# A change to a kernel

A Trainium2 kernel in raw Bass. Each change is traced through the code before it is run; then its result is given, and at the end why.

## The inputs

From the reference program:

~~~python
D_MODEL = 2048
BATCH = 1
SEQ = 256
DEPTH = 2
CHUNK = 64
N_MIXERS = 2
N_RET_LAYERS = (DEPTH + 1) // 2
N_SSD_LAYERS = DEPTH // 2
RMS_EPS = 1e-6
RET_HEAD_DK = 256
RET_HEADS = D_MODEL // RET_HEAD_DK
RET_QK = RET_HEADS * RET_HEAD_DK
RET_HEAD_DV = 2 * RET_HEAD_DK
RET_V = RET_HEADS * RET_HEAD_DV
RET_IN = 2 * RET_QK + 2 * RET_V
ROPE_BASE = 10000.0
GN_EPS = 1e-5
SSD_EXPAND = 2
SSD_D_INNER = SSD_EXPAND * D_MODEL
SSD_HEADDIM = 64
SSD_HEADS = SSD_D_INNER // SSD_HEADDIM
SSD_GROUPS = 8
SSD_HEADS_PER_GROUP = SSD_HEADS // SSD_GROUPS
SSD_STATE = 128
SSD_CONV_W = 4
SSD_CONV_DIM = SSD_D_INNER + 2 * SSD_GROUPS * SSD_STATE
SSD_IN = SSD_D_INNER + SSD_CONV_DIM + SSD_HEADS
SSD_NORM_GROUPS = SSD_GROUPS
D_FF = 4 * D_MODEL
kernel_name = "hybrid_retention_ssd_sandwich_trunk"
_drawn_inputs = setup_inputs
def setup_inputs(seed: int = 0) -> dict:
    key = jax.random.key(seed)
    ks = jax.random.split(key, 20)
    f32 = jnp.float32
    def nrm(k, shape, scale):
        return jax.random.normal(k, shape, f32) * scale
    def gain(k, shape):
        return 1.0 + 0.05 * jax.random.normal(k, shape, f32)
    x = jax.random.normal(ks[0], (BATCH, SEQ, D_MODEL), f32)
    norm_mix_pre = gain(ks[1], (DEPTH, D_MODEL))
    norm_mix_post = gain(ks[2], (DEPTH, D_MODEL))
    norm_ffn_pre = gain(ks[3], (DEPTH, D_MODEL))
    norm_ffn_post = gain(ks[4], (DEPTH, D_MODEL))
    ret_w_in = nrm(ks[5], (N_RET_LAYERS, D_MODEL, RET_IN), D_MODEL ** -0.5)
    ret_gn_w = gain(ks[6], (N_RET_LAYERS, RET_V))
    ret_w_out = nrm(ks[7], (N_RET_LAYERS, RET_V, D_MODEL), RET_V ** -0.5)
    ssd_w_in = nrm(ks[8], (N_SSD_LAYERS, D_MODEL, SSD_IN), D_MODEL ** -0.5)
    ssd_conv_w = nrm(ks[9], (N_SSD_LAYERS, SSD_CONV_W, SSD_CONV_DIM), SSD_CONV_W ** -0.5)
    ssd_conv_b = nrm(ks[10], (N_SSD_LAYERS, SSD_CONV_DIM), 0.02)
    dt0 = jnp.exp(jax.random.uniform(ks[11], (N_SSD_LAYERS, SSD_HEADS), f32,
                                     math.log(1e-3), math.log(1e-1)))
    ssd_dt_bias = dt0 + jnp.log(-jnp.expm1(-dt0))
    ssd_a_log = jnp.log(jax.random.uniform(ks[12], (N_SSD_LAYERS, SSD_HEADS), f32, 1.0, 16.0))
    ssd_d = gain(ks[13], (N_SSD_LAYERS, SSD_HEADS))
    ssd_norm_w = gain(ks[14], (N_SSD_LAYERS, SSD_D_INNER))
    ssd_w_out = nrm(ks[15], (N_SSD_LAYERS, SSD_D_INNER, D_MODEL), SSD_D_INNER ** -0.5)
    mlp_w_up = nrm(ks[16], (DEPTH, D_MODEL, D_FF), D_MODEL ** -0.5)
    mlp_w_down = nrm(ks[17], (DEPTH, D_FF, D_MODEL), D_FF ** -0.5)
    return {"x": x,
            "norm_mix_pre": norm_mix_pre, "norm_mix_post": norm_mix_post,
            "norm_ffn_pre": norm_ffn_pre, "norm_ffn_post": norm_ffn_post,
            "ret_w_in": ret_w_in, "ret_gn_w": ret_gn_w, "ret_w_out": ret_w_out,
            "ssd_w_in": ssd_w_in, "ssd_conv_w": ssd_conv_w, "ssd_conv_b": ssd_conv_b,
            "ssd_dt_bias": ssd_dt_bias, "ssd_a_log": ssd_a_log, "ssd_d": ssd_d,
            "ssd_norm_w": ssd_norm_w, "ssd_w_out": ssd_w_out,
            "mlp_w_up": mlp_w_up, "mlp_w_down": mlp_w_down}
def setup_inputs(seed=0):
    import zlib
    import numpy as np
    out = dict(_drawn_inputs(seed))
    spreads = {}
    factors = {'ssd_conv_b': 4.194, 'ssd_d': 3.108}
    for name, (base, spread) in spreads.items():
        noise = np.random.default_rng([zlib.crc32(name.encode()), seed]).standard_normal(out[name].shape)
        drawn = base * np.exp(spread * noise) if base else spread * noise
        out[name] = __import__('jax').numpy.asarray(drawn.astype(out[name].dtype))
    for name, factor in factors.items():
        out[name] = (out[name] * factor).astype(out[name].dtype)
    return out
~~~

## The kernel

This version passes the check below. Parts that the changes do not touch are left out, as marked.

~~~python
from contextlib import ExitStack
import numpy as np
import concourse.bass as bass
from concourse import mybir
ALU = mybir.AluOpType
ACT = mybir.ActivationFunctionType
AX_X = mybir.AxisListType.X
F32 = mybir.dt.float32
F32R = mybir.dt.float32r
BF16 = mybir.dt.bfloat16
P = 128
SEQ = 256
T = SEQ // P
D = 2048
KT = D // P
NB = 512
# ... lines 17 to 21 left out
NBANK = 4
DECAY_CHUNK = 64
HEADS = 8
DK = 256
DV = 512
PAIRS = HEADS // 2
INNER = 4096
GROUPS = 8
SHEADS = 64
HPG = SHEADS // GROUPS
HD = 64
TAPS = 4
CONV_KT = 48
FF_GROUPS = 4
RMS_EPS = 1e-6
# ... lines 37 to 50 stand in the diff
        self.full = turns * NBANK + (static + 1)
        self.turn = turns + static // NBANK
        self.static, self.turns = static, turns
    def __add__(self, n):
# ... lines 55 to 60 stand in the diff
    def next(self):
        self.n += 1
        return self.base + self.n
    def loop(self, i, per):
        self.start, self.per = self.base + self.n, per
        self.base, self.n = i * per + self.start, 0
    def end(self, times):
        assert self.n == self.per, (self.n, self.per)
        self.base, self.n = self.start + times * self.per, 0
def hybrid_trunk(nc, x, norm_mix_pre, norm_mix_post, norm_ffn_pre, norm_ffn_post, ret_w_in, ret_gn_w,
                 ret_w_out, ssd_w_in, ssd_conv_w, ssd_conv_b, ssd_dt_bias, ssd_a_log, ssd_d, ssd_norm_w,
                 ssd_w_out, mlp_w_up, mlp_w_down, rot_cos, rot_sin, ret_decay, masks, out):
    with ExitStack() as ctx:
        def sb(name, shape, dt=F32):
            return ctx.enter_context(nc.sbuf_tensor(name, shape, dt))
        def sem(name):
            return ctx.enter_context(nc.semaphore(name))
# ... lines 78 to 85 left out
        cols = sb("cols", [P, NCOLS])
        mask = sb("mask", [P, 3, P])
        ident, upto, after = mask[:, 0, :], mask[:, 1, :], mask[:, 2, :]
# ... lines 89 to 91 left out
        rstd = sb("rstd", [P, 8, T])
# ... lines 93 to 125 left out
        rows = part(10752, 4, P)
        acc = part(0, T, D)
        mw = part(4096, T, D)
        zt = part(8192, 2, 2, NB)
        wpost = part(10240, D)
# ... lines 131 to 154 left out
        gemm = ctx.enter_context(nc.psum_tensor("gemm", [P, 2, T, NB], F32))
        banks = ctx.enter_context(nc.psum_tensor("banks", [P, NBANK, NB], F32))
        raw_full = [sem(f"raw_full{i}") for i in range(RAW)]
        hi_ready, lo_ready, chunk_done = sem("hi_ready"), sem("lo_ready"), sem("chunk_done")
        drained = [sem(f"drained{i}") for i in range(2)]
# ... lines 160 to 169 stand in the diff
        head_rstd_ready, y_scaled = sem("head_rstd_ready"), sem("y_scaled")
        rms_cols_ready, ht_lo_ready = sem("rms_cols_ready"), sem("ht_lo_ready")
        conv_done = sem("conv_done")
        squared, acc_zero, mw_ready = sem("squared"), sem("acc_zero"), sem("mw_ready")
        dtw_hi_ready, dtw_lo_ready = sem("dtw_hi_ready"), sem("dtw_lo_ready")
        dt_abs, dt_exp, a_exp, da_ready = sem("dt_abs"), sem("dt_exp"), sem("a_exp"), sem("da_ready")
        woff_ready, conv_silu, bcg_ready = sem("woff_ready"), sem("conv_silu"), sem("bcg_ready")
        da_masked, m_done, x_ready, gated = sem("da_masked"), sem("m_done"), sem("x_ready"), sem("gated")
# ... lines 178 to 183 stand in the diff
        w_so_v = ssd_w_out[0].rearrange("(k p) n -> p k n", p=P)
        w_up_v = [mlp_w_up[i].rearrange("(k p) n -> p k n", p=P) for i in range(2)]
        w_dn_v = [mlp_w_down[i].rearrange("(k p) n -> p k n", p=P) for i in range(2)]
        block = ctx.enter_context(nc.Block())
        @block.sync
        def _(sp):
            def load_unit(u, w, kt0, col):
                for c in range(CH):
                    free = u * CH + (c - RAW + 1)
                    if not isinstance(free, int) or free > 0:
                        sp.wait_ge(lo_ready, free)
                    sp.dma_start(w_raw[:, c % RAW, :, :],
                                 w[:, bass.ds(kt0 + CK * c, CK), bass.ds(col, NB)]
                                 ).then_inc(raw_full[c % RAW], 16)
            def load_pair(p):
                u = p * 6 + U_RET
                load_unit(u, w_in_v, 0, p * 512)
                if not isinstance(p, int):
                    f = Fill(F_RET + 3, (p - 1) * 3)
                    sp.wait_ge(consumed[f.bank], f.turn + 1)
# ... lines 204 to 210 left out
            def load_out(u0, w):
                for b in range(4):
                    for half in range(2):
                        load_unit(u0 + 2 * b + half, w, KT * half, NB * b)
            def load_mlp(u0, layer):
                with sp.Fori(0, FF_GROUPS) as g:
                    for j in range(4):
# ... lines 218 to 223 stand in the diff
                             ).then_inc(x_full[i], 16)
            load_pair(0)
            with sp.Fori(1, PAIRS) as p:
# ... lines 227 to 229 left out
            for k, col in enumerate((8192, 8704, 9216, 9728)):
                load_unit(U_SSD + k, w_si_v, 0, col)
            with sp.Fori(1, GROUPS + 1) as g1:
                load_unit(g1 * 2 + (U_SSD + 2), w_si_v, 0, g1 * NB + (INNER - NB))
                load_unit(g1 * 2 + (U_SSD + 3), w_si_v, 0, g1 * NB + (-NB))
# ... lines 235 to 241 stand in the diff
        @block.tensor
        def _(pe):
            def chunk(u, c, hi, lo, kt0, par, start, stop):
# ... lines 245 to 269 left out
            def unit(u, par, turn, hi=ut_hi, lo=ut_lo, kt0=0, start=True, stop=True, turned=False, before={}, after_={}):
                if start and (not isinstance(turn, int) or turn > 0):
                    pe.wait_ge(drained[par], turn * 4)
# ... lines 273 to 283 left out
            def free(f):
                if not isinstance(f.turn, int) or f.turn > 0:
                    pe.wait_ge(consumed[f.bank], f.turn)
            def turn_to_channels(f, src):
                free(f)
                for kk in range(2):
                    for t in range(T):
                        at = SEQ * kk + P * t
                        tr = pe.transpose(banks[:, f.bank, at:at + P], src(t, kk), ident)
                tr.then_inc(bank_full, 1)
            def norm_fill(phase, j):
# ... lines 295 to 310 stand in the diff
            def rms_fill(f, n, src):
                pe.wait_ge(rms_cols_ready, n)
                free(f)
# ... lines 314 to 325 stand in the diff
                    g = f + (2 * hh + mt)
                    free(g)
                    w = SEQ - P * mt
                    for k in range(2):
                        s_ = pe.matmul(banks[:, g.bank, 0:w], kt_[:, hh, k, P * mt:P * (mt + 1)],
                                       qt[:, hh, k, P * mt:SEQ], start=(k == 0), stop=(k == 1))
                    s_.then_inc(bank_full, 1)
            def values(p, fs, f, hh):
                for mt in range(T):
                    g = fs + (2 * hh + mt)
                    pe.wait_ge(consumed[g.bank], g.turn + 1)
                pe.wait_ge(drained[hh], (p * 3 + (B_RET + 1)) * 4 + 4)
                for t in range(T):
# ... lines 339 to 344 left out
                    v_.then_inc(bank_full, 1)
# ... lines 346 to 352 left out
            def pair_rest(p):
                u, b = p * 6 + U_RET, p * 3 + B_RET
                unit_t(u + 1, 1, b, after_={1: [lambda: rms_fill(Fill(F_ROW0), 1, rms_cols0)]} if isinstance(p, int) else {})
                unit(u + 2, 0, b + 1)
                unit(u + 3, 1, b + 1, after_={3: [lambda: scores(p, pair_fill(p, 0), 0)],
                                              5: [lambda: scores(p, pair_fill(p, 0), 1)]})
                unit(u + 4, 0, b + 2)
                unit(u + 5, 1, b + 2, after_={1: [lambda: values(p, pair_fill(p, 0), pair_fill(p, 4), 0)],
# ... lines 361 to 367 stand in the diff
                pair_rest(p)
            def yt_wait(f):
                return [lambda: pe.wait_ge(consumed[f.bank], f.turn + 1)]
            def out_projection(u0, b0, tail0, tail1, waits0, waits1):
# ... lines 372 to 410 left out
            def dt_back():
# ... lines 412 to 415 left out
                for t in range(T):
                    tr = pe.transpose(banks[:, f.bank, SHEADS * t:SHEADS * (t + 1)],
                                      dt_t[0:SHEADS, P * t:P * (t + 1)], ident[0:SHEADS, 0:SHEADS])
                tr.then_inc(bank_full, 1)
            def decay_sums():
# ... lines 421 to 437 left out
            def back_fills(g, f):
                pe.wait_ge(conv_silu, g * 2 + 10)
                for t in range(T):
# ... lines 441 to 444 left out
                    b_.then_inc(bank_full, 1)
            def group_y(g, f):
                pe.wait_ge(x_ready, g * 5 + 3)
                pe.wait_ge(m_done, g * 4 + 4)
                for t in range(T):
# ... lines 450 to 454 left out
                    y_.then_inc(bank_full, 1)
                free(f + 2)
                pe.matmul(banks[:, (f + 2).bank, :], cb[:, 1, :], xoff, start=True, stop=True
                          ).then_inc(bank_full, 1)
            def group_out(g, f):
                pe.wait_ge(group_scaled, g * 2 + 2)
                for i in range(2):
# ... lines 462 to 468 stand in the diff
                4: [lambda: group_cb(0, Fill(F_G0)), lambda: group_seg(0, Fill(F_G0 + 1), 0)],
                5: [lambda: group_seg(0, Fill(F_G0 + 1), 1)],
                6: [lambda: group_seg(0, Fill(F_G0 + 1), 2)],
                7: [lambda: group_seg(0, Fill(F_G0 + 1), 3)]})
            unit(U_SSD + 5, 1, B_SSD + 2, after_={6: [lambda: back_fills(0, Fill(F_G0 + 5))]})
            with pe.Fori(1, GROUPS) as g:
                def gf(idx):
                    return Fill(F_G1 + idx, (g - 1) * 3)
                unit_t(g * 2 + (U_SSD + 4), 0, g + (B_SSD + 2), after_={
                    2: [lambda: group_y(g - 1, gf(0))],
                    4: [lambda: group_cb(g, gf(3)), lambda: group_seg(g, gf(4), 0)],
                    5: [lambda: group_seg(g, gf(4), 1)],
# ... lines 481 to 491 stand in the diff
        @block.scalar
        def _(act):
            def slot(u, c):
# ... lines 495 to 508 left out
            def block_done(u):
                act.wait_ge(chunk_done, u * CH + CH)
            def split_fill(f, dst, k, col, ready):
                act.wait_ge(bank_full, f.full)
                if col is None:
                    act.activation(dst[:, bass.ds(k, 2), :].rearrange("p a b -> p (a b)"), banks[:, f.bank, :], ACT.Copy
                                   ).then_inc(ready, 1)
# ... lines 516 to 519 left out
                s_.then_inc(ready, 1)
            def square(src, t, total, n):
                if not isinstance(n, int) or n >= T:
                    act.wait_ge(squares_done, n - (T - 1))
                act.activation(junk[:, t, :], src, ACT.Square, accum_out=total).then_inc(squares_done, 1)
            def norm_hi(phase, j):
                split_fill(Fill(F_PHASE[phase] + j), ut_hi, 2 * j, COL_PRE[phase] + 2 * j, ut_hi_ready)
            def squares(phase, b):
# ... lines 528 to 534 stand in the diff
            def root(k):
                act.wait_ge(var_ready, k + 1)
                act.activation(std[:, k, :], var[:, k, :], ACT.Sqrt).then_inc(std_ready, 1)
# ... lines 538 to 546 stand in the diff
                for c, fs in more.items():
                    at[c] = list(fs) + at.get(c, [])
                unit(u, at)
            for i, (src, n) in enumerate((
                    (norm_mix_pre.rearrange("l (k c) -> (l k) c", c=P), 32),
                    (norm_ffn_pre.rearrange("l (k c) -> (l k) c", c=P), 32),
                    (ret_gn_w.rearrange("l (k c) -> (l k) c", c=P), 32),
# ... lines 554 to 565 stand in the diff
                act.dma_start(dst, src.to_broadcast([P, SHEADS])
                              ).then_inc(ssdc_full, 16)
            def load_wpost(src, f_or_u):
                act.wait_ge(chunk_done, f_or_u * CH)
# ... lines 570 to 576 stand in the diff
                block_done(u)
                act.wait_ge(rstd_ready, k + 1)
                for t in range(T):
                    act.activation(dst[:, t, :], gemm[:, par, t, :], func, scale=rstd[:, k, t:t + 1]
                                   ).then_inc(drained[par], 2)
# ... lines 582 to 607 left out
            def out_projection(u0, k, post, tail0, tail1):
                for b in range(4):
                    at = dict(tail0) if b == 0 else {0: [lambda b=b: square_block(u0 + 2 * b - 1, (b - 1) % 2, k, b - 1)]}
                    unit(u0 + 2 * b, at)
                    at = dict(tail1) if b == 0 else {}
# ... lines 613 to 617 left out
            def mlp(phase, u0, post):
                def hidden(g, j):
                    block_done(g * 8 + (u0 + j))
                    for i in range(2):
                        act.activation(zt[:, j % 2, i, :], gemm[:, j % 2, i, :], ACT.Relu).then_inc(drained[j % 2], 2)
# ... lines 623 to 627 left out
                def rest(g, last):
                    u = g * 8 + u0
                    for j in range(1, 5):
                        unit(u + j, {0: [lambda j=j: hidden(g, j - 1)], 2: [lambda j=j: hidden_hi(g, j - 1)]})
# ... lines 632 to 639 stand in the diff
                b_last = b0 + 4 * (FF_GROUPS - 1) + 2
                first_unit(phase, u0)
                with act.Fori(0, FF_GROUPS - 1) as g:
                    rest(g, False)
                    unit(g * 8 + (u0 + 8))
# ... lines 645 to 657 left out
            def exp_a():
                act.wait_ge(ssdc_full, 48)
# ... lines 660 to 680 left out
            def group_root(g):
                act.wait_ge(group_var_ready, g + 1)
                act.activation(group_std[:, :], group_var[:, :], ACT.Sqrt).then_inc(group_std_ready, 1)
            def group_hi(g, f):
                for i in range(2):
                    split_fill(f + i, yt_hi, g * 4 + 2 * i, g * 4 + (COL_SN + 2 * i), yt_hi_ready)
# ... lines 687 to 705 left out
            def x_silu(g):
                return {3 + 2 * i: [lambda i=i: conv_out(g * 2 + 8, i, conv[:, 2 * i:2 * i + 2, :])] for i in range(2)}
            unit(U_SSD + 5, merged({0: [lambda: exp_seg(Fill(F_G0 + 1), 3)]}, x_silu(0)))
            with act.Fori(1, GROUPS) as g:
                def gf(idx):
                    return Fill(F_G1 + idx, (g - 1) * 3)
                u = g * 2 + (U_SSD + 4)
                unit(u, {0: [lambda: evacuate_block(u - 1, 1, sz, ACT.Silu, 4)],
                         5: [lambda: exp_seg(gf(4), 0)], 6: [lambda: exp_seg(gf(4), 1)],
# ... lines 715 to 725 stand in the diff
        def _(dve):
            steps = Steps()
# ... lines 728 to 739 left out
            def block_done(u):
                dve.wait_ge(chunk_done, u * CH + CH)
            def split_fill(f, hi, lo, k, col, ready, n):
                dve.wait_ge(ready, n)
                if col is None:
                    dve.tensor_tensor(lo[:, k:k + 2, :].rearrange("p a b -> p (a b)"), banks[:, f.bank, :],
                                      hi[:, k:k + 2, :].rearrange("p a b -> p (a b)").bitcast(F32),
                                      ALU.subtract).then_inc(consumed[f.bank], 1)
# ... lines 748 to 753 left out
                s_.then_inc(consumed[f.bank], 1)
            def norm_lo(phase, j):
                split_fill(Fill(F_PHASE[phase] + j), ut_hi, ut_lo, 2 * j, COL_PRE[phase] + 2 * j,
                           ut_hi_ready, 8 * phase + j + 1)
            def mean_square(k):
                n = steps.next()
                dve.tensor_reduce(var[:, k, :], ssq[:, k, :, :], AX_X, ALU.add).then_inc(dve_step, 1)
                dve.wait_ge(dve_step, n)
                dve.tensor_scalar(var[:, k, :], var[:, k, :], 1.0 / D, RMS_EPS, ALU.mult, ALU.add
                                  ).then_inc(var_ready, 1)
            def inverse(k):
                dve.wait_ge(std_ready, k + 1)
                dve.reciprocal(rstd[:, k, :], std[:, k, :]).then_inc(rstd_ready, 1)
            def pre_norm(phase):
                dve.wait_ge(squares_done, squares_before(2 * phase) + 8)
                mean_square(2 * phase)
                inverse(2 * phase)
                if phase % 2 == 1:
                    dve.wait_ge(rstd_ready, 2 * phase + 1)
                    n = steps.next()
# ... lines 774 to 809 stand in the diff
                dve.wait_ge(rstd_ready, k + 1)
                dve.tensor_copy(dst, rstd[:, k, :].unsqueeze(2).to_broadcast([P, T, P])).then_inc(rms_cols_ready, 1)
            def scale_tables():
                dve.wait_ge(rot_full, 32)
                f = Fill(F_ROW0)
                dve.wait_ge(bank_full, f.full)
                n = steps.next()
                dve.tensor_tensor(cos_t, cos_t, banks[:, f.bank, 0:SEQ], ALU.mult).then_inc(dve_step, 1)
                dve.tensor_tensor(sin_t, sin_t, banks[:, f.bank, 0:SEQ], ALU.mult).then_inc(consumed[f.bank], 1)
                dve.wait_ge(dve_step, n)
                dve.wait_ge(consumed[f.bank], f.turn + 1)
            def rotate(p, k):
# ... lines 822 to 824 left out
                for hh in range(2):
# ... lines 826 to 829 left out
                    r_.then_inc(drained[k], 2)
# ... lines 831 to 880 left out
            first_unit(0, U_RET)
            pair_rest(0)
            with dve.Fori(1, PAIRS) as p:
                steps.loop(p - 1, 8)
                unit(p * 6 + U_RET, pair_tail(p - 1))
# ... lines 886 to 906 stand in the diff
                    for i in range(2):
                        dve.wait_ge(ht_hi_ready, (g + (phase // 2) * FF_GROUPS) * 8 + (2 * j + i + 1))
# ... lines 909 to 912 left out
                def add_block(u, d):
                    block_done(u)
                    dve.wait_ge(acc_zero, phase // 2 + 1)
                    for t in range(T):
                        a = acc[:, t, NB * d:NB * (d + 1)]
                        dve.scalar_tensor_tensor(out=a, in0=gemm[:, d % 2, t, :], scalar=inv_ms[:, phase // 2, t:t + 1],
                                                 in1=a, op0=ALU.mult, op1=ALU.add).then_inc(drained[d % 2], 2)
                def rest(g):
                    u = g * 8 + u0
                    for j in range(1, 5):
# ... lines 923 to 936 stand in the diff
                dve.tensor_tensor(yt_lo[:, 28:32, :].rearrange("p a b -> p (a b)"), dt_raw.rearrange("p a b -> p (a b)"),
                                  yt_hi[:, 28:32, :].rearrange("p a b -> p (a b)").bitcast(F32), ALU.subtract
                                  ).then_inc(dtw_lo_ready, 1)
            def chained(make):
                n = steps.next()
                make().then_inc(dve_step, 1)
                dve.wait_ge(dve_step, n)
            def dt_input():
                f = Fill(F_DT_BACK)
                dve.wait_ge(bank_full, f.full)
                dve.wait_ge(rstd_ready, 5)
                dve.wait_ge(ssdc_full, 48)
# ... lines 949 to 951 left out
                s_.then_inc(consumed[f.bank], 1)
                dve.wait_ge(consumed[f.bank], f.turn + 1)
# ... lines 954 to 1055 left out
            def group_lo(g, f):
                for i in range(2):
                    split_fill(f + i, yt_hi, yt_lo, g * 4 + 2 * i, g * 4 + (COL_SN + 2 * i),
                               yt_hi_ready, g * 2 + (16 + i + 1))
# ... lines 1060 to 1083 left out
            with dve.Fori(1, GROUPS) as g:
                steps.loop(g - 1, 13)
                def gf(idx):
                    return Fill(F_G1 + idx, (g - 1) * 3)
                u = g * 2 + (U_SSD + 4)
                unit(u, {3: [lambda: gather_y(g - 1, gf(0))],
                         5: [lambda: mask_cb(gf(3))]})
                unit(u + 1, merged(x_conv(g), {
                    0: [lambda: weigh_scores(gf(4), gf(3), 0),
# ... lines 1093 to 1110 stand in the diff
            def rotate_add(p, k):
                dst = (qt, kt_)[k]
                for hh in range(2):
                    pool.wait_ge(drained[k], (p * 3 + B_RET) * 4 + 2 * (hh + 1))
                    for i in range(2):
                        pool.tensor_tensor(dst[:, hh, i, :], rot_a[:, hh, SEQ * i:SEQ * (i + 1)],
                                           rot_b[:, hh, SEQ * (1 - i):SEQ * (2 - i)], (ALU.subtract, ALU.add)[i]
                                           ).then_inc(rot_done, 1)
            def heads_scale(p):
                pool.wait_ge(head_rstd_ready, p + 1)
                for i in range(4):
                    if i % 2 == 0:
                        f = Fill(F_RET + 4 + i, p * 3)
                        pool.wait_ge(consumed[f.bank], f.turn + 1)
                        f = f + 1
                        pool.wait_ge(consumed[f.bank], f.turn + 1)
                    y = sg[:, i // 2, i % 2, :]
                    pool.tensor_tensor(y, y, head_rstd[:, i:i + 1].to_broadcast([P, NB]), ALU.mult).then_inc(y_scaled, 1)
            with pool.Fori(0, PAIRS) as p:
# ... lines 1130 to 1137 stand in the diff
                        for i in range(2):
                            pool.wait_ge(drained[j % 2], (g * 4 + (b0 + j // 2)) * 4 + 2 * (i + 1))
                            z = zt[:, j % 2, i, :]
                            pool.tensor_tensor(z, z, z, ALU.mult).then_inc(squared, 1)
                pool.wait_ge(wpost_full, 16 * (phase + 1))
                for d in range(4):
                    for t in range(T):
                        pool.wait_ge(drained[d % 2], (b0 + 14 + d // 2) * 4 + 2 * (t + 1))
# ... lines 1146 to 1151 stand in the diff
            def mask_da(g):
                for i in range(4):
                    t, q = i // 2, i % 2
                    pool.tensor_tensor(mm[:, i, :].rearrange("p (a b) -> p a b", a=4),
                                       upto.unsqueeze(1).to_broadcast([P, 4, P]),
                                       da[:, t, bass.ds(g * HPG + 4 * q, 4)].unsqueeze(2).to_broadcast([P, 4, P]),
                                       ALU.mult).then_inc(da_masked, 1)
            def x_products(g, back):
# ... lines 1160 to 1163 left out
                for t in range(T):
                    f = back + t
                    pool.wait_ge(consumed[f.bank], f.turn + 1)
# ... lines 1167 to 1182 left out
            def group_scale(g):
                pool.wait_ge(group_rstd_ready, g + 1)
                for t in range(T):
                    pool.tensor_tensor(yy[:, t, :], yy[:, t, :], group_rstd[:, t:t + 1].to_broadcast([P, NB]),
                                       ALU.mult).then_inc(group_scaled, 1)
# ... lines 1188 to 1193 left out
            with pool.Fori(1, GROUPS) as g:
                def gf(idx):
                    return Fill(F_G1 + idx, (g - 1) * 3)
# ... lines 1197 to 1199 left out
                pool.wait_ge(bank_full, gf(2).full)
                mask_da(g)
                gate(g - 1, gf(0))
                steps.end(GROUPS - 1)
                group_scale(g - 1)
            x_products(7, Fill(F_GTAIL - 2))
# ... lines 1206 to 1211 stand in the diff
_OUTS = [((1, SEQ, D), "float32")]
def _constants():
    f32 = np.float32
# ... lines 1215 to 1224 left out
    masks = np.stack([i[:, None] == i[None, :], i[:, None] <= i[None, :], i[:, None] > i[None, :]], axis=1)
# ... lines 1226 to 1231 left out
def kernel(**inputs):
# ... lines 1233 to 1239 left out
    for name, a in named:
        arrays[f"in_{name}_dram"] = a
        args.append(nc.dram_tensor(f"in_{name}_dram", a.shape, _mybir.dt.from_np(a.dtype), kind="ExternalInput").ap())
    for i, (shape, dtype) in enumerate(_OUTS):
        dt = _mybir.dt.from_np(_np.dtype(dtype))
        args.append(nc.dram_tensor(f"out_{i}_dram", shape, dt, kind="ExternalOutput").ap())
# ... lines 1246 to 1249 left out
~~~

## The check

Each version is built for the chip and then run in the instruction-level simulator with its race detector on. The run must end, and the outputs must be finite and agree with the reference within bounds. A version can fail by a data race, a semaphore race, a deadlock, NaN or inf, wrong values, a read of memory that it has not written, or a refusal by the build. The simulator fills memory that was never written with NaN and refuses most reads of bytes that still belong to an earlier tile. The race detector takes semaphore waits and drains, with what follows from them, as order. Queue order serves between TensorE's matmuls and transposes, except in the row-tile case below; on another engine it does not order a compute instruction's write after an earlier compute instruction's read, whatever the distance. It also counts as data races, when nothing orders them, two engines on one PSUM bank and 32-partition quadrant, reads included; two matmuls from different row tiles of one tiling mode into one bank and quadrant; and two Pool instructions in which different Q7 cores both read or both write the same 16 partitions, the cores being counted from each operand's start partition. A wait on an engine's compute instruction covers its earlier compute instructions. Most reads of SBUF or PSUM bytes last written under another tensor's name are refused, padding included.

## Change 1, to the kernel above

~~~diff
--- before.py
+++ after.py
@@ -37,14 +37,25 @@
 GN_EPS = 1e-5
 U_RET, U_RET_OUT, U_MLP0, U_SSD, U_SSD_OUT, U_MLP1, U_END = 0, 24, 32, 64, 84, 92, 124
 B_RET, B_RET_OUT, B_MLP0, B_SSD, B_SSD_OUT, B_MLP1 = 0, 12, 14, 30, 40, 42
-F_COLS, F_PHASE0, F_ROW0, F_RET, F_PHASE1, F_PHASE2 = 0, 1, 9, 10, 58, 66
-F_DT, F_DT_BACK, F_ROW2, F_DECAY, F_G0, F_G1, F_GTAIL, F_PHASE3 = 74, 75, 76, 77, 78, 85, 169, 174
+F_PHASE0 = 0
+F_ROW0 = F_PHASE0 + 8
+F_RET = F_ROW0 + 1
+F_PHASE1 = F_RET + 12 * PAIRS
+F_PHASE2 = F_PHASE1 + 8
+F_DT = F_PHASE2 + 8
+F_DT_BACK, F_ROW2, F_DECAY = F_DT + 1, F_DT + 2, F_DT + 3
+F_G0 = F_DECAY + 1
+F_G1 = F_G0 + 7
+F_GTAIL = F_G1 + 12 * (GROUPS - 1)
+F_PHASE3 = F_GTAIL + 5
 F_PHASE = (F_PHASE0, F_PHASE1, F_PHASE2, F_PHASE3)
-COL_PRE = (0, 32, 16, 48)
+COL_FFN = 32
+COL_PRE = (0, COL_FFN, 16, COL_FFN + 16)
 COL_GN = 64
 COL_SN = 96
 COL_CONV = 128
 NCOLS = COL_CONV + (TAPS + 1) * CONV_KT
+CONST_LOADS = 7
 class Fill:
     def __init__(self, static, turns=0):
         self.bank = static % NBANK
@@ -55,6 +66,10 @@
         return Fill(self.static + n, self.turns)
 def squares_before(k):
     return 8 * k + (2 * GROUPS if k > 4 else 0)
+def residual_source(k, b, t, drained, mw_ready):
+    if k % 4 == 1:
+        return drained[b % 2], 4 * ((B_RET_OUT if k == 1 else B_SSD_OUT) + b // 2) + 2 * (t + 1)
+    return mw_ready, 8 * (k // 4) + 2 * b + t + 1
 class Steps:
     def __init__(self):
         self.base, self.n = 0, 0
@@ -160,10 +175,11 @@
         bank_full = sem("bank_full")
         consumed = [sem(f"consumed{i}") for i in range(NBANK)]
         x_full = [sem(f"x_full{i}") for i in range(4)]
-        const_full, rot_full, ssdc_full = sem("const_full"), sem("rot_full"), sem("ssdc_full")
+        mask_full, const_full, cols_full, cols_ready = sem("mask_full"), sem("const_full"), sem("cols_full"), sem("cols_ready")
+        rot_full, ssdc_full = sem("rot_full"), sem("ssdc_full")
         decay_full, wpost_full, dtw_full = sem("decay_full"), sem("wpost_full"), sem("dtw_full")
         ut_hi_ready, yt_hi_ready, ht_hi_ready = sem("ut_hi_ready"), sem("yt_hi_ready"), sem("ht_hi_ready")
-        h_ready, squares_done = sem("h_ready"), sem("squares_done")
+        h_ready, squares_done = [sem(f"h_ready{t}") for t in range(T)], sem("squares_done")
         var_ready, std_ready, rstd_ready = sem("var_ready"), sem("std_ready"), sem("rstd_ready")
         dve_step, pool_step = sem("dve_step"), sem("pool_step")
         rot_done, head_var_ready, head_std_ready = sem("rot_done"), sem("head_var_ready"), sem("head_std_ready")
@@ -178,6 +194,12 @@
         group_var_ready = sem("group_var_ready")
         group_std_ready, group_rstd_ready = sem("group_std_ready"), sem("group_rstd_ready")
         group_scaled, out_done = sem("group_scaled"), sem("out_done")
+        def residual_half(engine, k, j, t):
+            ready, n = residual_source(k, j // 2, t, drained, mw_ready)
+            engine.wait_ge(ready, n)
+            c = slice(SEQ * j, SEQ * (j + 1))
+            engine.scalar_tensor_tensor(out=h[:, t, c], in0=mw[:, t, c], scalar=rstd[:, k, t:t + 1], in1=h[:, t, c],
+                                        op0=ALU.mult, op1=ALU.add).then_inc(h_ready[t], 1)
         w_in_v = ret_w_in[0].rearrange("(k p) n -> p k n", p=P)
         w_ro_v = ret_w_out[0].rearrange("(k p) n -> p k n", p=P)
         w_si_v = ssd_w_in[0].rearrange("(k p) n -> p k n", p=P)
@@ -218,6 +240,7 @@
                         load_unit(g * 8 + (u0 + j), w_up_v[layer], 0, g * 2048 + NB * j)
                     for j in range(4):
                         load_unit(g * 8 + (u0 + 4 + j), w_dn_v[layer], g * KT, NB * j)
+            sp.dma_start(mask[:, :, :], masks.rearrange("p (a b) -> p a b", a=3)).then_inc(mask_full, 16)
             for i in range(4):
                 sp.dma_start(h[:, :, NB * i:NB * (i + 1)],
                              x[0].rearrange("(t p) d -> p t d", p=P)[:, :, NB * i:NB * (i + 1)]
@@ -235,7 +258,8 @@
             load_out(U_SSD_OUT, w_so_v)
             load_mlp(U_MLP1, 1)
             for i in range(4):
-                sp.wait_ge(h_ready, 24 + 2 * (i + 1))
+                for t in range(T):
+                    sp.wait_ge(h_ready[t], 8 * 3 + 2 * (i + 1))
                 sp.dma_start(out[0].rearrange("(t p) d -> p t d", p=P)[:, :, NB * i:NB * (i + 1)],
                              h[:, :, NB * i:NB * (i + 1)]).then_inc(out_done, 16)
             sp.wait_ge(out_done, 64)
@@ -295,16 +319,29 @@
                 if phase == 0:
                     pe.wait_ge(x_full[j // 2], 16)
                 else:
-                    pe.wait_ge(h_ready, 8 * (phase - 1) + 2 * (j // 2) + 2)
+                    for t in range(T):
+                        pe.wait_ge(h_ready[t], 8 * (phase - 1) + j + 1)
                 turn_to_channels(Fill(F_PHASE[phase] + j),
                                  lambda t, kk: h[:, t, P * (2 * j + kk):P * (2 * j + kk + 1)])
             def ut_ready(phase, j):
                 f = Fill(F_PHASE[phase] + j)
                 pe.wait_ge(consumed[f.bank], f.turn + 1)
+            def columns(loads, parts):
+                pe.wait_ge(const_full, loads)
+                at = 0
+                for i, n in enumerate(parts):
+                    tr = pe.transpose(gemm[:, 1, 0, at:at + n], rows[0:n, i, :], ident[0:n, 0:n])
+                    at += n
+                tr.then_inc(cols_full, 1)
             def first_unit(phase, u, turn, more={}):
-                for j in range(3):
+                for j in range(2):
                     norm_fill(phase, j)
+                if phase == 0:
+                    columns(16, (COL_FFN,))
                 aft = {c: [lambda c=c: norm_fill(phase, c + 3)] for c in range(5)}
+                aft[0].insert(0, lambda: norm_fill(phase, 2))
+                if phase == 0:
+                    aft[2] += [lambda: pe.wait_ge(cols_ready, 1), lambda: columns(16 * CONST_LOADS, (128, 96, 96, 48))]
                 for c, fs in more.items():
                     aft[c] = aft.get(c, []) + list(fs)
                 unit_t(u, 0, turn, before={c: [lambda c=c: ut_ready(phase, c)] for c in range(CH)}, after_=aft)
@@ -314,12 +351,6 @@
                 for t in range(T):
                     tr = pe.transpose(banks[:, f.bank, P * t:P * (t + 1)], src[:, t, :], ident)
                 tr.then_inc(bank_full, 1)
-            pe.wait_ge(const_full, 16 * 10)
-            at = 0
-            for i, n in enumerate((128, 96, 96, 48)):
-                tr = pe.transpose(banks[:, 0, at:at + n], rows[0:n, i, :], ident[0:n, 0:n])
-                at += n
-            tr.then_inc(bank_full, 1)
             def scores(p, f, hh):
                 pe.wait_ge(rot_done, p * 8 + (4 + 2 * (hh + 1)))
                 for mt in range(T):
@@ -361,7 +392,9 @@
                                               3: [lambda: values(p, pair_fill(p, 0), pair_fill(p, 4), 1)]})
             def pair_tail(p):
                 return {5: [lambda: heads_out(pair_fill(p, 8), p, 0)], 7: [lambda: heads_out(pair_fill(p, 8), p, 1)]}
+            pe.wait_ge(mask_full, 16)
             first_unit(0, U_RET, B_RET)
+            pe.wait_ge(cols_ready, 2)
             pair_rest(0)
             with pe.Fori(1, PAIRS) as p:
                 unit_t(p * 6 + U_RET, 0, p * 3 + B_RET, after_=pair_tail(p - 1))
@@ -462,7 +495,7 @@
                     turn_to_channels(f + i, lambda t, kk: yy[:, t, P * (2 * i + kk):P * (2 * i + kk + 1)])
             first_unit(2, U_SSD, B_SSD, {6: [dt_product]})
             unit_t(U_SSD + 1, 1, B_SSD, after_={0: [dt_back], 1: [lambda: rms_fill(Fill(F_ROW2), 2, rms_cols2)],
-                                                6: [decay_sums]})
+                                                7: [decay_sums]})
             unit_t(U_SSD + 2, 0, B_SSD + 1)
             unit_t(U_SSD + 3, 1, B_SSD + 1)
             unit_t(U_SSD + 4, 0, B_SSD + 2, after_={
@@ -481,11 +514,11 @@
                     6: [lambda: group_seg(g, gf(4), 2)],
                     7: [lambda: group_seg(g, gf(4), 3)]})
                 unit(g * 2 + (U_SSD + 5), 1, g + (B_SSD + 2), after_={
-                    2: [lambda: group_out(g - 1, gf(8))],
+                    4: [lambda: group_out(g - 1, gf(8))],
                     6: [lambda: back_fills(g, gf(10))]})
             out_projection(
                 U_SSD_OUT, B_SSD_OUT, {2: [lambda: group_y(7, Fill(F_GTAIL))]},
-                {2: [lambda: group_out(7, Fill(F_GTAIL + 3))]},
+                {4: [lambda: group_out(7, Fill(F_GTAIL + 3))]},
                 {0: [w for j in range(2) for w in yt_wait(Fill(F_G1 + 72 + 8 + j))]},
                 {6 + j: yt_wait(Fill(F_GTAIL + 3 + j)) for j in range(2)})
             mlp(3, U_MLP1, B_MLP1)
@@ -528,7 +561,8 @@
                 if phase == 0:
                     act.wait_ge(x_full[b], 16)
                 else:
-                    act.wait_ge(h_ready, 8 * (phase - 1) + 2 * b + 2)
+                    for t in range(T):
+                        act.wait_ge(h_ready[t], 8 * (phase - 1) + 2 * b + 2)
                 for t in range(T):
                     square(h[:, t, NB * b:NB * (b + 1)], t, ssq[:, 2 * phase, t, b:b + 1],
                            squares_before(2 * phase) + 2 * b + t)
@@ -538,9 +572,9 @@
             def first_unit(phase, u, more={}):
                 if phase > 0:
                     root(2 * phase - 1)
-                for j in range(3):
+                for j in range(2):
                     norm_hi(phase, j)
-                at = {c: [lambda c=c: norm_hi(phase, c + 3)] for c in range(5)}
+                at = {c: [lambda c=c: norm_hi(phase, c + 2)] for c in range(6)}
                 for b, c in enumerate((1, 3, 4, 5)):
                     at.setdefault(c, []).append(lambda b=b: squares(phase, b))
                 at.setdefault(7, []).append(lambda: root(2 * phase))
@@ -554,12 +588,12 @@
                     (ssd_norm_w.rearrange("l (k c) -> (l k) c", c=P), 32))):
                 act.dma_start(rows[32 * i:32 * (i + 1), 0, :], src).then_inc(const_full, 16)
             conv_rows = ssd_conv_w[0].rearrange("a (k c) -> a k c", c=P)
-            for i in range(TAPS):
-                act.dma_start(rows[CONV_KT * (i % 2):CONV_KT * (i % 2 + 1), 1 + i // 2, :], conv_rows[i]
+            taps = ssd_conv_w[0].rearrange("a (k c) -> (a k) c", c=P)
+            for i in range(2):
+                act.dma_start(rows[0:2 * CONV_KT, 1 + i, :], taps[2 * CONV_KT * i:2 * CONV_KT * (i + 1), :]
                               ).then_inc(const_full, 16)
             act.dma_start(rows[0:CONV_KT, 3, :], ssd_conv_b.rearrange("l (k c) -> (l k) c", c=P)
                           ).then_inc(const_full, 16)
-            act.dma_start(mask[:, :, :], masks.rearrange("p (a b) -> p a b", a=3)).then_inc(const_full, 16)
             act.dma_start(cos_t, rot_cos[:, :]).then_inc(rot_full, 16)
             act.dma_start(sin_t, rot_sin[:, :]).then_inc(rot_full, 16)
             for dst, src in ((d_bc, ssd_d), (a_bc, ssd_a_log), (dtb_bc, ssd_dt_bias)):
@@ -570,7 +604,7 @@
                 act.dma_start(wpost, src.to_broadcast([P, D])).then_inc(wpost_full, 16)
             for c in range(LEAD):
                 slot(-1, CH - LEAD + c)
-            act.wait_ge(consumed[0], 1)
+            act.wait_ge(cols_ready, 1)
             def pair_fill(p, idx):
                 return Fill(F_RET + idx, p * 3)
             def evacuate_block(u, par, dst, func, k):
@@ -632,8 +666,8 @@
                     for j in range(1, 4):
                         unit(u + 4 + j, {2: [lambda j=j: square_acc(j - 1)]} if last else {})
                 def square_acc(d):
-                    act.wait_ge(drained[d % 2], (b_last + d // 2) * 4 + 4)
                     for t in range(T):
+                        act.wait_ge(drained[d % 2], (b_last + d // 2) * 4 + 2 * (t + 1))
                         square(acc[:, t, NB * d:NB * (d + 1)], t, ssq[:, 2 * phase + 1, t, d:d + 1],
                                squares_before(2 * phase + 1) + 2 * d + t)
                 b0 = B_MLP0 if phase == 1 else B_MLP1
@@ -715,11 +749,11 @@
                          7: [lambda: exp_seg(gf(4), 2), lambda: group_square(g - 1)]})
                 unit(u + 1, merged({0: [lambda: exp_seg(gf(4), 3)]}, {
                     1: [lambda: group_root(g - 1)],
-                    3: [lambda: group_hi(g - 1, gf(8))]}, x_silu(g)))
+                    5: [lambda: group_hi(g - 1, gf(8))]}, x_silu(g)))
             out_projection(U_SSD_OUT, 5, norm_mix_post[1:2, :], {
                 0: [lambda: evacuate_block(U_SSD + 19, 1, sz, ACT.Silu, 4)],
                 7: [lambda: group_square(7)]},
-                {1: [lambda: group_root(7)], 3: [lambda: group_hi(7, Fill(F_GTAIL + 3))]})
+                {1: [lambda: group_root(7)], 5: [lambda: group_hi(7, Fill(F_GTAIL + 3))]})
             mlp(3, U_MLP1, norm_ffn_post[1:2, :])
             root(7)
         @block.vector
@@ -774,36 +808,42 @@
                     r = rstd[:, 2 * phase, :]
                     dve.tensor_tensor(inv_ms[:, phase // 2, :], r, r, ALU.mult).then_inc(dve_step, 1)
                     dve.wait_ge(dve_step, n)
-            def residual(k, b):
-                dve.wait_ge(rstd_ready, k + 1)
-                for t in range(T):
-                    hb = h[:, t, NB * b:NB * (b + 1)]
-                    dve.scalar_tensor_tensor(out=hb, in0=mw[:, t, NB * b:NB * (b + 1)], scalar=rstd[:, k, t:t + 1],
-                                             in1=hb, op0=ALU.mult, op1=ALU.add).then_inc(h_ready, 1)
-            def first_unit(phase, u, more={}):
+            def residual(k, j):
+                if j == 0:
+                    dve.wait_ge(rstd_ready, k + 1)
+                residual_half(dve, k, j, 0)
+            def post_norm(k):
+                dve.wait_ge(squares_done, squares_before(k) + 8)
+                mean_square(k)
+                inverse(k)
+            def first_unit(phase, u, more={}, late=()):
+                at = {c: [lambda c=c: norm_lo(phase, c + 2)] for c in range(6)}
                 if phase > 0:
-                    mean_square(2 * phase - 1)
-                    inverse(2 * phase - 1)
-                    residual(2 * phase - 1, 0)
-                norm_lo(phase, 0)
-                if phase > 0:
-                    residual(2 * phase - 1, 1)
-                norm_lo(phase, 1)
-                norm_lo(phase, 2)
-                at = {c: [lambda c=c: norm_lo(phase, c + 3)] for c in range(5)}
-                if phase > 0:
-                    at[0].append(lambda: residual(2 * phase - 1, 2))
-                    at[2].append(lambda: residual(2 * phase - 1, 3))
+                    k = 2 * phase - 1
+                    post_norm(k)
+                    residual(k, 0)
+                    residual(k, 1)
+                    norm_lo(phase, 0)
+                    residual(k, 2)
+                    residual(k, 3)
+                    norm_lo(phase, 1)
+                    at[0] += [lambda: residual(k, 4), lambda: residual(k, 5)] + list(late)
+                    at[1] += [lambda: residual(k, 6), lambda: residual(k, 7)]
+                else:
+                    norm_lo(phase, 0)
+                    norm_lo(phase, 1)
+                    at[4].append(lambda: copy_columns(1, COL_FFN, NCOLS))
                 at.setdefault(7, []).append(lambda: pre_norm(phase))
                 for c, fs in more.items():
                     at[c] = list(fs) + at.get(c, [])
                 unit(u, at)
+            def copy_columns(n, a, b):
+                dve.wait_ge(cols_full, n + 1)
+                dve.tensor_copy(cols[:, a:b], gemm[:, 1, 0, a:b]).then_inc(cols_ready, 1)
+                dve.wait_ge(cols_ready, n + 1)
             for c in range(LEAD):
                 slot(-1, CH - LEAD + c)
-            dve.wait_ge(bank_full, 1)
-            dve.tensor_copy(cols[:, 0:COL_CONV], banks[:, 0, 0:COL_CONV])
-            dve.tensor_copy(cols[:, COL_CONV:NCOLS], banks[:, 0, COL_CONV:NCOLS]).then_inc(consumed[0], 1)
-            dve.wait_ge(consumed[0], 1)
+            copy_columns(0, 0, COL_FFN)
             def pair_fill(p, idx):
                 return Fill(F_RET + idx, p * 3)
             def spread_rms(k, dst):
@@ -886,21 +926,22 @@
                 heads_lo(p - 1, 1)
                 pair_rest(p)
                 steps.end(PAIRS - 1)
+            def weigh_tile(par, b, n, t):
+                dve.wait_ge(squares_done, squares_before(1 if n == 1 else 5) + 2 * b + t + 1)
+                dve.tensor_tensor(mw[:, t, NB * b:NB * (b + 1)], gemm[:, par, t, :],
+                                  wpost[:, NB * b:NB * (b + 1)], ALU.mult).then_inc(drained[par], 2)
             def weigh_block(u, par, b, n):
                 block_done(u)
-                dve.wait_ge(squares_done, squares_before(1 if n == 1 else 5) + 2 * b + 2)
                 dve.wait_ge(wpost_full, 16 * n)
                 for t in range(T):
-                    dve.tensor_tensor(mw[:, t, NB * b:NB * (b + 1)], gemm[:, par, t, :],
-                                      wpost[:, NB * b:NB * (b + 1)], ALU.mult).then_inc(drained[par], 2)
+                    weigh_tile(par, b, n, t)
             def out_projection(u0, b0, n, tail0, tail1):
                 for b in range(4):
                     at = dict(tail0) if b == 0 else {0: [lambda b=b: weigh_block(u0 + 2 * b - 1, (b - 1) % 2, b - 1, n)]}
                     unit(u0 + 2 * b, at)
                     unit(u0 + 2 * b + 1, tail1 if b == 0 else {})
-                weigh_block(u0 + 7, 1, 3, n)
-                for par in range(2):
-                    dve.wait_ge(drained[par], 4 * (b0 + 2))
+                block_done(u0 + 7)
+                weigh_tile(1, 3, n, 0)
             out_projection(U_RET_OUT, B_RET_OUT, 1, pair_tail(3), {0: [lambda: heads_lo(3, 1)]})
             def mlp(phase, u0, b0):
                 def hidden_lo(g, j):
@@ -923,14 +964,12 @@
                         unit(u + j, {3: [lambda j=j: hidden_lo(g, j - 1)]})
                     for j in range(1, 4):
                         unit(u + 4 + j, {0: [lambda j=j: add_block(u + 3 + j, j - 1)]})
-                first_unit(phase, u0)
+                first_unit(phase, u0, late=[lambda: weigh_tile(1, 3, phase, 1)])
                 with dve.Fori(0, FF_GROUPS - 1) as g:
                     rest(g)
                     unit(g * 8 + (u0 + 8), {0: [lambda: add_block(g * 8 + (u0 + 7), 3)]})
                 rest(FF_GROUPS - 1)
                 add_block(u0 + 31, 3)
-                dve.wait_ge(squares_done, squares_before(2 * phase + 1) + 8)
-                dve.wait_ge(mw_ready, (phase // 2 + 1) * 8)
             mlp(1, U_MLP0, B_MLP0)
             def dt_lo():
                 dve.wait_ge(dtw_hi_ready, 1)
@@ -1093,18 +1132,17 @@
                         lambda: weigh_scores(gf(4), gf(3), 1), lambda: group_variance(g - 1)],
                     1: [lambda: weigh_scores(gf(4), gf(3), 2), lambda: weigh_scores(gf(4), gf(3), 3),
                         lambda: group_inverse(g - 1)],
-                    3: [lambda: group_lo(g - 1, gf(8))],
+                    5: [lambda: group_lo(g - 1, gf(8))],
                     7: [lambda: x_back(gf(10))]}))
                 steps.end(GROUPS - 1)
             out_projection(U_SSD_OUT, B_SSD_OUT, 3, {
                 3: [lambda: gather_y(7, Fill(F_GTAIL))]},
                 {0: [lambda: group_variance(7)], 1: [lambda: group_inverse(7)],
-                 3: [lambda: group_lo(7, Fill(F_GTAIL + 3))]})
+                 5: [lambda: group_lo(7, Fill(F_GTAIL + 3))]})
             mlp(3, U_MLP1, B_MLP1)
-            mean_square(7)
-            inverse(7)
-            for b in range(4):
-                residual(7, b)
+            post_norm(7)
+            for j in range(8):
+                residual(7, j)
         @block.gpsimd
         def _(pool):
             steps = Steps()
@@ -1130,8 +1168,12 @@
                 rotate_add(p, 0)
                 rotate_add(p, 1)
                 heads_scale(p)
+            def residual(k):
+                pool.wait_ge(rstd_ready, k + 1)
+                for j in range(8):
+                    residual_half(pool, k, j, 1)
             def mlp(phase, u0, b0):
-                pool.wait_ge(h_ready, 8 * phase)
+                residual(2 * phase - 1)
                 pool.memset(acc, 0.0).then_inc(acc_zero, 1)
                 with pool.Fori(0, FF_GROUPS) as g:
                     for j in range(4):
@@ -1146,6 +1188,7 @@
                         c = slice(NB * d, NB * (d + 1))
                         pool.tensor_tensor(mw[:, t, c], acc[:, t, c], wpost[:, c], ALU.mult).then_inc(mw_ready, 1)
             mlp(1, U_MLP0, B_MLP0)
+            residual(3)
             def copy_bc(g):
                 pool.tensor_copy(bcg[:, 0, :], bt[:, g, :])
                 pool.tensor_copy(bcg[:, 1, :], ct[:, g, :]).then_inc(bcg_ready, 1)
@@ -1206,6 +1249,7 @@
             gate(7, Fill(F_GTAIL))
             group_scale(7)
             mlp(3, U_MLP1, B_MLP1)
+            residual(7)
 _INS = ["x", "norm_mix_pre", "norm_mix_post", "norm_ffn_pre", "norm_ffn_post", "ret_w_in", "ret_gn_w", "ret_w_out",
         "ssd_w_in", "ssd_conv_w", "ssd_conv_b", "ssd_dt_bias", "ssd_a_log", "ssd_d", "ssd_norm_w", "ssd_w_out",
         "mlp_w_up", "mlp_w_down"]
~~~

### Trace

1. Hunks in order.
 - Fill constants: `F_COLS` goes and every fill index drops by one. `COL_FFN = 32`, `CONST_LOADS = 7`.
 - `residual_source` added.
 - New semaphores `mask_full`, `cols_full`, `cols_ready`. `h_ready` becomes two, one per row tile. `residual_half` added.
 - Sync: the mask load moves here on `mask_full`; the output stores wait on both `h_ready`.
 - TensorE: `columns` transposes `rows` into `gemm[:, 1, 0, ...]` in two steps. Two norm fills, not three, come before the first unit. `decay_sums` and `group_out` move later.
 - ScalarE: per-tile waits; tap loads go from four to two; the start waits `cols_ready` 1; `square_acc` waits per tile.
 - VectorE: half-block residuals for t=0, `copy_columns`, `weigh_tile`; two closing waits removed.
 - Pool: residuals for t=1, in SBUF `h`, `mw`, `rstd`.

2. Fill numbering. F_PHASE0=0, F_ROW0=8, F_RET=9, F_PHASE1=9+48=57, F_PHASE2=65, F_DT=73, F_DECAY=76, F_G0=77, F_G1=84, F_GTAIL=84+84=168, F_PHASE3=173. Each is the old value less one, as fits the loss of the column fill, whose `bank_full` and `consumed[0]` increments go too. `U_` and `B_` values stay. This closes.

3. Layout of `cols`. Tile 0 of `rows` holds four 32-row groups, so columns 0:128. Tiles 1 and 2 hold 96 rows each in `(a k)` order: taps 0 and 1, then 2 and 3, as the old `CONV_KT * (i % 2)` placing gave. The bias is 48 rows. The sum 128+96+96+48 = 368 = NCOLS. Good.

4. Is the scratch `gemm[:, 1, 0]` free? The fp32 tile [P, 2, T, 512] puts each (par, t) in one 2 KiB bank. The first user of parity 1 is `unit_t(u + 1, 1, b)` in `pair_rest(0)`, and `pe.wait_ge(cols_ready, 2)` stands before it. The second `columns` overwrites columns 0:32 only after `pe.wait_ge(cols_ready, 1)`, the increment of the VectorE copy that reads them. Unit 0 has parity 0. No bank conflict shows.

5. Does the start deadlock? TensorE: mask wait, fills 0 and 1, `columns(16, ...)`, which needs only `const_full`. VectorE then copies and raises `cols_ready` to 1; ScalarE passes. At chunk 2 TensorE issues the second `columns` after `const_full` 112; VectorE copies at slot 4 and TensorE needs it only after the unit. ScalarE issued all its const loads before its wait. No cycle.

6. Does `const_full` at 16 mean that `norm_mix_pre` has landed? The first call is `columns(16, (COL_FFN,))`, so `pe.wait_ge(const_full, 16)` and then `pe.transpose(gemm[:, 1, 0, 0:32], rows[0:32, 0, :], ident[0:32, 0:32])`. The rows come from the i=0 load: `act.dma_start(rows[32 * i:32 * (i + 1), 0, :], src).then_inc(const_full, 16)`. In that loop i=1, 2, 3 follow at once into rows 32:64, 64:96, 96:128 on the same semaphore, then two tap loads and the bias: 4+2+1 = 7 loads, 112 in all. Between the i=0 and i=1 loads the printed loop holds no wait, and nothing holds the later ones back until the 16 is seen.

7. Could queue order rescue it? All seven are issued from ScalarE. The Trainium skill's DMA page says that completion is not FIFO per issuing engine, that each engine taking part posts its own +1, and that two DMAs in flight on one semaphore let a wait pass before the earlier one has landed. So 16 may be 9 increments of load 0 and 7 of load 1, or all 16 of load 1. The old code waited for 160, its full total of ten loads, which no mixture could meet early. The second call's 112 is again the full total. The first wait is therefore one that different increments can meet, and `rows[0:32, 0, :]` may be unwritten when TensorE reads it. Nothing on the TensorE side adds another wait: `mask_full` and `x_full` belong to other loads from Sync. The fault stands.

8. Remaining places: do other partial waits share this flaw? `ssdc_full` waits 48 for three loads and `rot_full` 32 for two. `mask_full` has one load. These close.

9. Residuals. VectorE alone increments `h_ready[0]` and Pool alone `h_ready[1]`, so counts are unambiguous. For k=1, j=7, t=0: `drained[1]` ≥ 4*(12+1)+2 = 54, met by `weigh_tile(1, 3, n, 0)`. For t=1: 56, met by the late `weigh_tile` at slot 0. Fill j reads h up to 256(j+1) and waits both `h_ready` at 8*(phase-1)+j+1; exact. ScalarE squares of block b wait 2b+2; exact.

10. Does the late tile block TensorE? MLP0 unit 0 has parity 0, turn 14: `drained[0]` ≥ 56, already met after U_RET_OUT. Parity 1 needs 56 at the next unit, after VectorE's slot 0. Fill 4, after chunk 1, needs residual 4, issued at slot 0. No cycle appears in the printed lines.

11. Removed waits. `mw_ready` full waits are replaced by `residual_source`: k=3, t gives 2b+t+1, in Pool's own d, t order. `square_acc` waits `2 * (t + 1)` on `add_block`'s increments, which run in t order. The Pool memset of `acc` now follows Pool's eight residuals, whose last wait is `drained[1]` 56, after the last `weigh_tile`. Closed.

12. Forecast. The residual split looks sound. The first wait of the kernel's column setup, `const_full` ≥ 16 under seven loads in flight on one semaphore, is exposed on every schedule and comes before any other doubtful place. It should be reported as a semaphore race; a data race on `rows` is the same fault seen from the memory side.

Verdict before the run: it fails with a semaphore race (chance of passing: 8 in 100).

### Result

The version was refused by the build.

~~~text
ValueError: I-19203: Engine Pool is invalid for TensorScalarPtr instruction. Must be DVE. A scalar_tensor_tensor runs only on the Vector engine (DVE), and the compiler refuses the program. Use nc.vector.scalar_tensor_tensor
  line 1190, in _: mlp(1, U_MLP0, B_MLP0)
  line 1176, in mlp: residual(2 * phase - 1)
  line 1174, in residual: residual_half(pool, k, j, 1)
  line 201, in residual_half: engine.scalar_tensor_tensor(out=h[:, t, c], in0=mw[:, t, c], scalar=rstd[:, k, t:t + 1], in1=h[:, t, c],
~~~

## Trying a fix

The build rejects `scalar_tensor_tensor` (TensorScalarPtr) on Pool. The failing version's lines 1190, 1176, 1174 and 201 lead from `mlp(1, U_MLP0, B_MLP0)` through `residual(2 * phase - 1)` to the change's `residual_half(pool, k, j, 1)`. All four Pool residuals, k = 1, 5, 3 and 7, reach that `residual_half` call. Returning them to VectorE would undo the split. Pool needs a `tensor_tensor` multiply by broadcast `rstd`, as `heads_scale` has, then an add. The add reads the product, so it waits on a semaphore; eight increments per residual give `8 * (k // 2) + j + 1`. Separately, steps 6 and 7 find that `const_full` 16 can be met by other loads. A semaphore for load 0 alone mends that, leaving six loads, 96, on `const_full`.

~~~diff
--- before.py
+++ after.py
@@ -56,5 +56,5 @@
 COL_CONV = 128
 NCOLS = COL_CONV + (TAPS + 1) * CONV_KT
-CONST_LOADS = 7
+CONST_LOADS = 6
 class Fill:
     def __init__(self, static, turns=0):
@@ -178,4 +178,5 @@
         mask_full, const_full, cols_full, cols_ready = sem("mask_full"), sem("const_full"), sem("cols_full"), sem("cols_ready")
         rot_full, ssdc_full = sem("rot_full"), sem("ssdc_full")
+        pre_full, half_scaled = sem("pre_full"), sem("half_scaled")
         decay_full, wpost_full, dtw_full = sem("decay_full"), sem("wpost_full"), sem("dtw_full")
         ut_hi_ready, yt_hi_ready, ht_hi_ready = sem("ut_hi_ready"), sem("yt_hi_ready"), sem("ht_hi_ready")
@@ -327,6 +328,6 @@
                 f = Fill(F_PHASE[phase] + j)
                 pe.wait_ge(consumed[f.bank], f.turn + 1)
-            def columns(loads, parts):
-                pe.wait_ge(const_full, loads)
+            def columns(ready, loads, parts):
+                pe.wait_ge(ready, loads)
                 at = 0
                 for i, n in enumerate(parts):
@@ -338,9 +339,10 @@
                     norm_fill(phase, j)
                 if phase == 0:
-                    columns(16, (COL_FFN,))
+                    columns(pre_full, 16, (COL_FFN,))
                 aft = {c: [lambda c=c: norm_fill(phase, c + 3)] for c in range(5)}
                 aft[0].insert(0, lambda: norm_fill(phase, 2))
                 if phase == 0:
-                    aft[2] += [lambda: pe.wait_ge(cols_ready, 1), lambda: columns(16 * CONST_LOADS, (128, 96, 96, 48))]
+                    aft[2] += [lambda: pe.wait_ge(cols_ready, 1),
+                               lambda: columns(const_full, 16 * CONST_LOADS, (128, 96, 96, 48))]
                 for c, fs in more.items():
                     aft[c] = aft.get(c, []) + list(fs)
@@ -587,5 +589,5 @@
                     (ret_gn_w.rearrange("l (k c) -> (l k) c", c=P), 32),
                     (ssd_norm_w.rearrange("l (k c) -> (l k) c", c=P), 32))):
-                act.dma_start(rows[32 * i:32 * (i + 1), 0, :], src).then_inc(const_full, 16)
+                act.dma_start(rows[32 * i:32 * (i + 1), 0, :], src).then_inc(const_full if i else pre_full, 16)
             conv_rows = ssd_conv_w[0].rearrange("a (k c) -> a k c", c=P)
             taps = ssd_conv_w[0].rearrange("a (k c) -> (a k) c", c=P)
@@ -1172,5 +1174,11 @@
                 pool.wait_ge(rstd_ready, k + 1)
                 for j in range(8):
-                    residual_half(pool, k, j, 1)
+                    ready, n = residual_source(k, j // 2, 1, drained, mw_ready)
+                    pool.wait_ge(ready, n)
+                    c = slice(SEQ * j, SEQ * (j + 1))
+                    m = mw[:, 1, c]
+                    pool.tensor_tensor(m, m, rstd[:, k, 1:2].to_broadcast([P, SEQ]), ALU.mult).then_inc(half_scaled, 1)
+                    pool.wait_ge(half_scaled, 8 * (k // 2) + j + 1)
+                    pool.tensor_tensor(h[:, 1, c], h[:, 1, c], m, ALU.add).then_inc(h_ready[1], 1)
             def mlp(phase, u0, b0):
                 residual(2 * phase - 1)
~~~

Pool now has only `tensor_tensor` forms that the kernel already uses there. The product overwrites `mw` for t=1, which no other printed reader needs, and `h_ready[1]` still gains eight per residual. The first column transpose waits for its own load, and the second has load 0 from that earlier wait. Two more semaphores are taken. The main risk is a hidden race around the late `weigh_tile` and the left-out reload of `wpost`, since the build refusal hid the simulator's findings. Chance of passing: 70 in 100.

The patched version passed the check.

The pass confirms the legal Pool pair and its `half_scaled` wait in the simulator; the patched version was not run on a chip. The patch cures the fault and keeps the split by row tile. It gives up Pool's fused form: each half-block is now a multiply, a wait and an add. The `pre_full` hunks went in together with it, and no run tested them alone, so the pass does not prove them needed.

## Why change 1 failed

The build's message supplies the deciding rule: a `scalar_tensor_tensor` belongs to the Vector engine alone. It is a rule of engine choice, so no wait, count or memory layout can make the Pool call legal. Before the change these lines were protected because `residual` ran wholly on `dve`, and Pool took only forms that the build accepts there.

On a chip. The build refuses this version, so no program exists and nothing reaches a chip.

The trace in hindsight. Steps 9 and 11 are where the trace missed the fault. They checked the counts and the order of Pool's residuals; neither asked whether Pool may issue the instruction in `residual_half`. For Pool, step 1 named the work and its buffers but not the instruction. The printed code gave a warning: every other printed `scalar_tensor_tensor` is issued by `dve`, while `heads_scale` and `group_scale` scale on Pool with `tensor_tensor` and a broadcast operand.

Steps 6 and 7 reason soundly that `const_full` ≥ 16 can be met by mixed loads, since the increments of the later loads are ordered neither after that wait nor, across engines, after the sixteen increments of load 0. The refused build never reached that wait, and the patched version removes it, so no run shows it as a failure. Step 7's "all 16 of load 1" goes too far: both loads move 32 rows, so by the Trainium skill's DMA page each uses the same 16 engines, and an engine's increment for load 1 lands only after its earlier writes, those of load 0 included.

Step 12's "The residual split looks sound" is false of the Pool half. Its claim that the `const_full` wait comes before any other doubtful place is false too, since the build refuses before any wait runs. Step 1's "two closing waits removed" omits the `drained[par]` waits dropped from `out_projection`, and one of the two, the `squares_done` wait, was moved into `post_norm`.

To carry over. When a change passes an engine as a parameter to a helper, or moves work from one engine to another, check that every instruction concerned is allowed on each engine that will issue it: here `scalar_tensor_tensor` is refused on Pool.
